# Output projection: order of the residual reload, the first weight splits and the residual update on the Vector engine

A Trainium2 kernel in raw Bass, reviewed for correctness before it was run.

## The reference

~~~python
import math
import numpy as np
import jax
import jax.numpy as jnp
from jax import lax
D_MODEL = 2048
BATCH = 1
SEQ = 512
DEPTH = 1
HEAD_DIM = 128
N_FOX_HEADS = 8
N_NSA_HEADS = 8
N_NSA_KV_HEADS = 2
NSA_GROUP = N_NSA_HEADS // N_NSA_KV_HEADS
FOX_WIDTH = N_FOX_HEADS * HEAD_DIM
NSA_WIDTH = N_NSA_HEADS * HEAD_DIM
NSA_KV_WIDTH = N_NSA_KV_HEADS * HEAD_DIM
MIX_WIDTH = FOX_WIDTH + NSA_WIDTH
N_BRANCH = 3
CMP_BLOCK = 32
CMP_STRIDE = 16
SEL_BLOCK = 64
N_SEL = 8
WINDOW = 512
Q_BLOCK = 128
N_BUCKETS = 32
MAX_DISTANCE = 128
D_FF = -(-(8 * D_MODEL) // (3 * 256)) * 256
N_MOD = 6
IN_SPLITS = (FOX_WIDTH, FOX_WIDTH, FOX_WIDTH, N_FOX_HEADS, NSA_WIDTH,
             N_BRANCH * NSA_KV_WIDTH, N_BRANCH * NSA_KV_WIDTH, N_BRANCH * N_NSA_HEADS)
IN_WIDTH = 3 * FOX_WIDTH + N_FOX_HEADS + NSA_WIDTH + 2 * N_BRANCH * NSA_KV_WIDTH + N_BRANCH * N_NSA_HEADS
SCALE = HEAD_DIM ** -0.5
EPS = 1e-6
NEG = -1e30
FORCE = 1e6
kernel_name = 'hymba_fox_nsa_adaln_block'
def rms_norm(x, gain):
    xf = x.astype(jnp.float32)
    y = xf * lax.rsqrt(jnp.mean(xf * xf, axis=-1, keepdims=True) + EPS)
    return (y * gain.astype(jnp.float32)).astype(x.dtype)
def masked_softmax(logits, valid):
    p = jax.nn.softmax(jnp.where(valid, logits, NEG), axis=-1)
    return jnp.where(valid, p, 0.0)
def t5_bucket(dist):
    n = jnp.maximum(dist, 0)
    max_exact = N_BUCKETS // 2
    nf = jnp.maximum(n, 1).astype(jnp.float32)
    large = max_exact + (jnp.log(nf / max_exact) / math.log(MAX_DISTANCE / max_exact)
                         * (N_BUCKETS - max_exact)).astype(jnp.int32)
    large = jnp.minimum(large, N_BUCKETS - 1)
    return jnp.where(n < max_exact, n, large)
def to_blocks(a):
    b, s = a.shape[:2]
    return jnp.moveaxis(a.reshape(b, s // Q_BLOCK, Q_BLOCK, *a.shape[2:]), 1, 0)
def from_blocks(a):
    nb, b, qb = a.shape[:3]
    return jnp.moveaxis(a, 0, 1).reshape(b, nb * qb, *a.shape[3:])
def forgetting_attention(q, k, v, f_logit, f_bias):
    b, s = q.shape[:2]
    log_f = jax.nn.log_sigmoid(f_logit.astype(jnp.float32) + f_bias.astype(jnp.float32))
    cum = jnp.cumsum(log_f, axis=1)
    cum_k = jnp.transpose(cum, (0, 2, 1))
    kpos = jnp.arange(s)
    def one_block(args):
        qb, cq, q0 = args
        qpos = q0 + jnp.arange(Q_BLOCK)
        logits = jnp.einsum('bqhd,bkhd->bhqk', qb, k).astype(jnp.float32) * SCALE
        logits = logits + jnp.transpose(cq, (0, 2, 1))[..., None] - cum_k[:, :, None, :]
        p = masked_softmax(logits, kpos[None, :] <= qpos[:, None])
        return jnp.einsum('bhqk,bkhd->bqhd', p.astype(v.dtype), v)
    starts = jnp.arange(s // Q_BLOCK, dtype=jnp.int32) * Q_BLOCK
    return from_blocks(lax.map(one_block, (to_blocks(q), to_blocks(cum), starts)))
def compress_blocks(kv, pos_emb, w1, w2):
    b, s = kv.shape[:2]
    n_cmp = (s - CMP_BLOCK) // CMP_STRIDE + 1
    idx = np.arange(n_cmp)[:, None] * CMP_STRIDE + np.arange(CMP_BLOCK)[None, :]
    blocks = kv[:, idx] + pos_emb[None, None, :, None, :]
    flat = jnp.transpose(blocks, (0, 1, 3, 2, 4)).reshape(b, n_cmp, N_NSA_KV_HEADS, CMP_BLOCK * HEAD_DIM)
    return jax.nn.silu(flat @ w1) @ w2
def selection_matrix(n_cmp, n_slc):
    r, q = SEL_BLOCK // CMP_STRIDE, CMP_BLOCK // CMP_STRIDE
    tgt = (r * np.arange(n_slc)[:, None, None] + np.arange(r)[None, :, None]
           - np.arange(q)[None, None, :]).reshape(n_slc, -1)
    return (np.arange(n_cmp)[:, None, None] == tgt[None]).sum(-1).astype(np.float32)
def native_sparse_attention(q, k_br, v_br, gates, k_gain, cmp_pos, cmp_w1, cmp_w2, rel_bias):
    b, s = q.shape[:2]
    hkv, grp = N_NSA_KV_HEADS, NSA_GROUP
    kc = rms_norm(compress_blocks(k_br[:, :, 0], cmp_pos[0], cmp_w1[0], cmp_w2[0]), k_gain[0])
    vc = compress_blocks(v_br[:, :, 0], cmp_pos[1], cmp_w1[1], cmp_w2[1])
    k_slc = rms_norm(k_br[:, :, 1], k_gain[1])
    k_win = rms_norm(k_br[:, :, 2], k_gain[2])
    n_cmp = kc.shape[1]
    n_slc = s // SEL_BLOCK
    top_n = min(N_SEL, n_slc)
    cmp_end = jnp.arange(n_cmp) * CMP_STRIDE + CMP_BLOCK - 1
    sel_m = jnp.asarray(selection_matrix(n_cmp, n_slc))
    ksb = k_slc.reshape(b, n_slc, SEL_BLOCK, hkv, HEAD_DIM).transpose(0, 3, 1, 2, 4)
    vsb = v_br[:, :, 1].reshape(b, n_slc, SEL_BLOCK, hkv, HEAD_DIM).transpose(0, 3, 1, 2, 4)
    pad = ((0, 0), (WINDOW, 0), (0, 0), (0, 0))
    kw = jnp.pad(k_win, pad)
    vw = jnp.pad(v_br[:, :, 2], pad)
    tb = rel_bias.reshape(N_BUCKETS, hkv, grp)
    b_ix = jnp.arange(b)[:, None, None, None]
    h_ix = jnp.arange(hkv)[None, None, :, None]
    blk_ids = jnp.arange(n_slc)
    def one_block(args):
        qb, gb, q0 = args
        qpos = q0 + jnp.arange(Q_BLOCK)
        qg = qb.reshape(b, Q_BLOCK, hkv, grp, HEAD_DIM)
        d_c = qpos[:, None] - cmp_end[None, :]
        s_c = jnp.einsum('bqhgd,bchd->bqhgc', qg, kc).astype(jnp.float32) * SCALE
        s_c = s_c + tb[t5_bucket(d_c)].transpose(0, 2, 3, 1)
        p_c = masked_softmax(s_c, (d_c >= 0)[:, None, None, :])
        o_c = jnp.einsum('bqhgc,bchd->bqhgd', p_c.astype(vc.dtype), vc)
        imp = jnp.einsum('bqhc,cj->bqhj', p_c.sum(axis=3), sel_m)
        cur = (qpos // SEL_BLOCK)[:, None]
        forced = (blk_ids[None, :] == 0) | (blk_ids[None, :] == cur) | (blk_ids[None, :] == cur - 1)
        imp = jnp.where(forced[None, :, None, :], FORCE, imp)
        imp = jnp.where((blk_ids[None, :] <= cur)[None, :, None, :], imp, -jnp.inf)
        top_s, top_i = lax.top_k(imp, top_n)
        ks = ksb[b_ix, h_ix, top_i].reshape(b, Q_BLOCK, hkv, top_n * SEL_BLOCK, HEAD_DIM)
        vs = vsb[b_ix, h_ix, top_i].reshape(b, Q_BLOCK, hkv, top_n * SEL_BLOCK, HEAD_DIM)
        spos = (top_i[..., None] * SEL_BLOCK + jnp.arange(SEL_BLOCK)).reshape(b, Q_BLOCK, hkv, -1)
        d_s = qpos[None, :, None, None] - spos
        valid_s = (d_s >= 0) & jnp.repeat(jnp.isfinite(top_s), SEL_BLOCK, axis=-1)
        s_s = jnp.einsum('bqhgd,bqhkd->bqhgk', qg, ks).astype(jnp.float32) * SCALE
        s_s = s_s + tb[t5_bucket(d_s), h_ix].transpose(0, 1, 2, 4, 3)
        p_s = masked_softmax(s_s, valid_s[:, :, :, None, :])
        o_s = jnp.einsum('bqhgk,bqhkd->bqhgd', p_s.astype(vs.dtype), vs)
        kwb = lax.dynamic_slice_in_dim(kw, q0, WINDOW + Q_BLOCK, axis=1)
        vwb = lax.dynamic_slice_in_dim(vw, q0, WINDOW + Q_BLOCK, axis=1)
        wpos = q0 - WINDOW + jnp.arange(WINDOW + Q_BLOCK)
        d_w = qpos[:, None] - wpos[None, :]
        valid_w = (d_w >= 0) & (d_w < WINDOW) & (wpos[None, :] >= 0)
        s_w = jnp.einsum('bqhgd,bkhd->bqhgk', qg, kwb).astype(jnp.float32) * SCALE
        s_w = s_w + tb[t5_bucket(d_w)].transpose(0, 2, 3, 1)
        p_w = masked_softmax(s_w, valid_w[:, None, None, :])
        o_w = jnp.einsum('bqhgk,bkhd->bqhgd', p_w.astype(vwb.dtype), vwb)
        g = gb.reshape(b, Q_BLOCK, hkv, grp, N_BRANCH)
        o = g[..., 0:1] * o_c + g[..., 1:2] * o_s + g[..., 2:3] * o_w
        return o.reshape(b, Q_BLOCK, N_NSA_HEADS, HEAD_DIM)
    starts = jnp.arange(s // Q_BLOCK, dtype=jnp.int32) * Q_BLOCK
    return from_blocks(lax.map(one_block, (to_blocks(q), to_blocks(gates), starts)))
def setup_inputs(seed: int = 0) -> dict:
    key = jax.random.key(seed)
    ks = jax.random.split(key, 20)
    nrm = lambda k, shape, sc: jax.random.normal(k, shape, jnp.float32) * sc
    gain = lambda k, shape: 1.0 + 0.02 * jax.random.normal(k, shape, jnp.float32)
    return {
        'x': nrm(ks[0], (BATCH, SEQ, D_MODEL), 1.0),
        'c': nrm(ks[1], (BATCH, D_MODEL), 1.0),
        'ada_w': nrm(ks[2], (DEPTH, D_MODEL, N_MOD * D_MODEL), 0.02),
        'ada_b': nrm(ks[3], (DEPTH, N_MOD * D_MODEL), 0.02),
        'norm1_gain': gain(ks[4], (DEPTH, D_MODEL)),
        'norm2_gain': gain(ks[5], (DEPTH, D_MODEL)),
        'w_in': nrm(ks[6], (DEPTH, D_MODEL, IN_WIDTH), D_MODEL ** -0.5),
        'fox_f_bias': jax.random.uniform(ks[7], (DEPTH, N_FOX_HEADS), jnp.float32, 1.0, 4.0),
        'fox_q_gain': gain(ks[8], (DEPTH, HEAD_DIM)),
        'fox_k_gain': gain(ks[9], (DEPTH, HEAD_DIM)),
        'nsa_q_gain': gain(ks[10], (DEPTH, HEAD_DIM)),
        'nsa_k_gain': gain(ks[11], (DEPTH, N_BRANCH, HEAD_DIM)),
        'nsa_cmp_pos': nrm(ks[12], (DEPTH, 2, CMP_BLOCK, HEAD_DIM), 0.1),
        'nsa_cmp_w1': nrm(ks[13], (DEPTH, 2, CMP_BLOCK * HEAD_DIM, HEAD_DIM), (CMP_BLOCK * HEAD_DIM) ** -0.5),
        'nsa_cmp_w2': nrm(ks[14], (DEPTH, 2, HEAD_DIM, HEAD_DIM), HEAD_DIM ** -0.5),
        'rel_bias': nrm(ks[15], (N_BUCKETS, N_NSA_HEADS), 0.1),
        'mix_out_gain': gain(ks[16], (DEPTH, MIX_WIDTH)),
        'w_out': nrm(ks[17], (DEPTH, MIX_WIDTH, D_MODEL), MIX_WIDTH ** -0.5),
        'ffn_w_gate': nrm(ks[18], (DEPTH, D_MODEL, D_FF), D_MODEL ** -0.5),
        'ffn_w_up': nrm(jax.random.fold_in(ks[18], 1), (DEPTH, D_MODEL, D_FF), D_MODEL ** -0.5),
        'ffn_w_down': nrm(ks[19], (DEPTH, D_FF, D_MODEL), D_FF ** -0.5),
    }
def reference(x, c, ada_w, ada_b, norm1_gain, norm2_gain, w_in, fox_f_bias, fox_q_gain, fox_k_gain,
              nsa_q_gain, nsa_k_gain, nsa_cmp_pos, nsa_cmp_w1, nsa_cmp_w2, rel_bias, mix_out_gain,
              w_out, ffn_w_gate, ffn_w_up, ffn_w_down):
    b, s = x.shape[:2]
    split_points = np.cumsum(IN_SPLITS)[:-1].tolist()
    for layer in range(DEPTH):
        mod = (jax.nn.silu(c) @ ada_w[layer] + ada_b[layer])[:, None, :]
        sh1, sc1, g1, sh2, sc2, g2 = jnp.split(mod, N_MOD, axis=-1)
        h = rms_norm(x, norm1_gain[layer]) * (1 + sc1) + sh1
        proj = h @ w_in[layer]
        fq, fk, fv, ff, nq, nk, nv, ng = jnp.split(proj, split_points, axis=-1)
        fq = rms_norm(fq.reshape(b, s, N_FOX_HEADS, HEAD_DIM), fox_q_gain[layer])
        fk = rms_norm(fk.reshape(b, s, N_FOX_HEADS, HEAD_DIM), fox_k_gain[layer])
        fv = fv.reshape(b, s, N_FOX_HEADS, HEAD_DIM)
        o_fox = forgetting_attention(fq, fk, fv, ff, fox_f_bias[layer])
        nq = rms_norm(nq.reshape(b, s, N_NSA_HEADS, HEAD_DIM), nsa_q_gain[layer])
        nk = nk.reshape(b, s, N_BRANCH, N_NSA_KV_HEADS, HEAD_DIM)
        nv = nv.reshape(b, s, N_BRANCH, N_NSA_KV_HEADS, HEAD_DIM)
        ng = jax.nn.sigmoid(ng.reshape(b, s, N_NSA_HEADS, N_BRANCH))
        o_nsa = native_sparse_attention(nq, nk, nv, ng, nsa_k_gain[layer], nsa_cmp_pos[layer],
                                        nsa_cmp_w1[layer], nsa_cmp_w2[layer], rel_bias)
        y = jnp.concatenate([
            rms_norm(o_fox.reshape(b, s, FOX_WIDTH), mix_out_gain[layer, :FOX_WIDTH]),
            rms_norm(o_nsa.reshape(b, s, NSA_WIDTH), mix_out_gain[layer, FOX_WIDTH:]),
        ], axis=-1)
        x = x + g1 * (y @ w_out[layer])
        h2 = rms_norm(x, norm2_gain[layer]) * (1 + sc2) + sh2
        ffn = (jax.nn.silu(h2 @ ffn_w_gate[layer]) * (h2 @ ffn_w_up[layer])) @ ffn_w_down[layer]
        x = x + g2 * ffn
    return x
_drawn_inputs = setup_inputs
def setup_inputs(seed=0):
    import zlib
    import numpy as np
    out = dict(_drawn_inputs(seed))
    spreads = {}
    factors = {'norm1_gain': 7.249,
     'norm2_gain': 4.745,
     'fox_q_gain': 8.0,
     'fox_k_gain': 8.0,
     'nsa_q_gain': 8.0,
     'nsa_k_gain': 8.0,
     'rel_bias': 6.188,
     'mix_out_gain': 5.473}
    for name, (base, spread) in spreads.items():
        noise = np.random.default_rng([zlib.crc32(name.encode()), seed]).standard_normal(out[name].shape)
        drawn = base * np.exp(spread * noise) if base else spread * noise
        out[name] = jnp.asarray(drawn.astype(out[name].dtype))
    for name, factor in factors.items():
        out[name] = (out[name] * factor).astype(out[name].dtype)
    return out
~~~

## The kernel before

This version deadlocked:

~~~text
DeadlockException: Deadlock detected!
simulate(): machine quiescent with 6 timeline(s) still parked — deadlock:
  core 0 I-10243: parked on SemWait { wait: SyncWait { sync_type: semaphore, id: 215, ant_name: Some("xT_in"), wait_mode: sem_ge_imm, wait_value: Some(16), wait_reg: None }, receive_overhead_ns: 11 }
  core 0 I-10805: parked on SemWait { wait: SyncWait { sync_type: semaphore, id: 96, ant_name: Some("barrier_Pool_Activation_PE_DVE_SP_gather"), wait_mode: sem_ge_imm, wait_value: Some(4), wait_reg: None }, receive_overhead_ns: 8 }
  core 0 I-4516: parked on SemWait { wait: SyncWait { sync_type: semaphore, id: 148, ant_name: Some("w_lo"), wait_mode: sem_ge_imm, wait_value: Some(89), wait_reg: None }, receive_overhead_ns: 12 }
  core 0 I-658: parked on SemWait { wait: SyncWait { sync_type: semaphore, id: 148, ant_name: Some("w_lo"), wait_mode: sem_ge_imm, wait_value: Some(89), wait_reg: None }, receive_overhead_ns: 0 }
  core 0 I-7818: parked on SemWait { wait: SyncWait { sync_type: semaphore, id: 149, ant_name: Some("w_used"), wait_mode: sem_ge_imm, wait_value: Some(89), wait_reg: None }, receive_overhead_ns: 8 }
  core 0 I-7820: parked on DeviceAcquire { device: Engine { engine: Activation, component: WAIT_STAGE }, role: OTHER, parts: DeviceParts { mask: 65535, mode: 0 } }
  Core 0: DVE waits for SP, SP waits for DVE.
  The program has branches, so an instruction said to be still to come may never run.
[cut]
~~~

Parts that the change does not touch are left out, as marked.

~~~python
from contextlib import ExitStack
import numpy as np
import concourse.bass as bass
from concourse import mybir
F32 = mybir.dt.float32
F32R = mybir.dt.float32r
BF16 = mybir.dt.bfloat16
ALU = mybir.AluOpType
ACT = mybir.ActivationFunctionType
AX = mybir.AxisListType
P = 128
S = 512
ST = S // P
D = 2048
KT = D // P
NH = 8
DFF = 5632
NBUCKET, MAXDIST = 32, 128
CB, CS = 32, 16
NCMP = (S - CB) // CS + 1
SCALE = P ** -0.5
EPS = 1e-6
NEG = -1e30
C_FQ, C_FV, C_FF, C_NQ, C_NK = 0, 2048, 3072, 3080, 4104
C_NV = C_NK + 768
C_NG = C_NV + 768
NSMALL = 32
CK = 2
CW = 512
NSTAGE, NW = 4, 2
GCH = KT // CK
G_OUT, G_FF = 11, 15
NFB = DFF // CW
NREV, NFWD = 640, 992
R_C, R_N1, R_N2, R_MIX, R_FQ, R_FK, R_NQ, R_NK = 0, 16, 32, 48, 64, 65, 66, 67
NPAR = 70
TS = (3, 2, 1, 0)
S_AT = {3: (0, 0), 2: (1, 0), 1: (2, 0), 0: (2, 256)}
T_AT = {0: (3, 0), 1: (4, 0), 3: (4, 384), 2: (5, 0)}
T_SB = {0: 0, 1: 512, 3: 896, 2: 1024}
P_SB = {3: 0, 2: 512, 1: 896, 0: 1152}
ADA_STEPS = 128
# ... lines 43 to 50 left out
def hybrid_layer(nc, A, out):
    with ExitStack() as ctx:
        base = (nc.sbuf_base + 63) // 64 * 64
        RH, RQ = base, base + 65536
        RW = RQ + 57344
        RX = RW + 32768
        RM = RX + 32768
        def at(name, shape, dt, offset):
            return nc.alloc_sbuf_tensor_at(name, shape, dt, offset=offset)
        def sem(name):
            return ctx.enter_context(nc.semaphore(name))
# ... lines 62 to 153 left out
        PS = ctx.enter_context(nc.psum_tensor("PS", [P, 8, S], F32))
        xT_d = nc.dram_tensor("xT_d", [P, KT * S], F32, kind="Internal").ap()
        line_d = nc.dram_tensor("line_d", [NH, NREV + NFWD], F32, kind="Internal").ap()
# ... lines 157 to 192 left out
        ssy_pe, ry_done = sem("ssy_pe"), sem("ry_done")
        xT_in, x1_sq, x1_acc = sem("xT_in"), sem("x1_sq"), sem("x1_acc")
        ssh_pe, rh_done, h2_t, h2_hi, h2_lo = sem("ssh_pe"), sem("rh_done"), sem("h2_t"), sem("h2_hi"), sem("h2_lo")
        g_hi, g_lo, pool_s = sem("g_hi"), sem("g_lo"), sem("pool_self")
# ... lines 197 to 214 left out
        NATURAL = (4, 5, 10)
        NORMED = (0, 1, 2, 3, 6, 7, 8)
# ... lines 217 to 241 left out
        UF = NH
# ... lines 243 to 256 left out
        def _(sp):
# ... lines 258 to 328 left out
            w_o_t = w_o.rearrange("(k p) n -> p k n", p=P)
            for g in range(G_OUT, G_FF):
                for j in range(GCH):
                    c = GCH * g + j
                    free_stage(c)
                    c0 = CW * (g - G_OUT)
                    sp.dma_start(stage[:, c % NSTAGE, :, :],
                                 w_o_t[:, CK * j:CK * j + CK, c0:c0 + CW]).then_inc(stage_in[c % NSTAGE], 16)
                if g == G_OUT:
                    sp.wait_ge(y_full, KT)
                    sp.dma_start(xT[:, :, :].rearrange("p k s -> p (k s)"), xT_d).then_inc(xT_in, 16)
            gate_w = A["ffn_w_gate"][0].rearrange("(k p) n -> p k n", p=P)
            up_w = A["ffn_w_up"][0].rearrange("(k p) n -> p k n", p=P)
# ... lines 342 to 371 left out
        def _(pe):
# ... lines 373 to 584 left out
            pe.wait_ge(ry_done, 2)
            for g in range(G_OUT, G_FF):
                gemm(GCH * g, bank(g, 0), uses(g), columns_tile,
                     before=(lambda k: pe.wait_ge(y_lo, k + 1)) if g == G_OUT else None)
            pe.wait_ge(x1_acc, KT)
            pe.wait_ge(bank_free[0], uses(16))
# ... lines 591 to 637 left out
        def _(act):
# ... lines 639 to 779 left out
            for k in range(KT):
# ... lines 781 to 783 left out
                if k == 1:
                    hi(GCH * G_OUT)
                    hi(GCH * G_OUT + 1)
            def square_x1(g):
                for t in range(4):
                    n = 4 * (g - G_OUT) + t
                    act.wait_ge(bank_free[bank(g, t)], uses(g + 2))
                    if n >= 2:
                        act.wait_ge(x1_acc, n - 1)
                    f(x1_sqt[:, n % 2, :], xT[:, n, :], ACT.Square).then_inc(x1_sq, 1)
            for g in range(G_OUT, G_FF):
                for j in range(2 if g == G_OUT else 0, GCH):
                    hi(GCH * g + j)
                    if g > G_OUT and j == 1:
                        square_x1(g - 1)
            c = GCH * G_FF
# ... lines 800 to 841 left out
        def _(dve):
# ... lines 843 to 880 left out
            for k in range(KT + 1):
# ... lines 882 to 888 left out
                if k >= 1:
                    dve.wait_ge(h_hi, k)
                    v.tensor_tensor(hlo[:, k - 1, :], xt0[:, k - 1, :], hhi[:, k - 1, :].bitcast(F32),
                                    ALU.subtract).then_inc(h_lo, 1)
            def lo(c):
                dve.wait_ge(w_hi, c + 1)
                v.tensor_tensor(wlo[:, c % NW, :, :], stage[:, c % NSTAGE, :, :], whi[:, c % NW, :, :].bitcast(F32),
                                ALU.subtract).then_inc(w_lo, 1)
            def lo_at(c, j):
                dve.wait_ge(w_hi, c + j + 1)
                v.tensor_tensor(wlo[:, j % NW, :, :], stage[:, j % NSTAGE, :, :], whi[:, j % NW, :, :].bitcast(F32),
                                ALU.subtract).then_inc(w_lo, 1)
            def ada(a):
                k, half = a % 32 // 2, a % 2
                part = acc[:, a // 32 % 2, 1024 * half:1024 * (half + 1)]
                dve.wait_ge(ada_in[a % 3], 16 * (a // 3 + 1))
                src = ada_ring[:, a % 3, :]
                if k == 0:
                    v.tensor_scalar(part, src, silu_c[:, 0:1], None, ALU.mult).then_inc(ada_acc, 1)
                else:
                    dve.wait_ge(ada_acc, a - 1)
                    v.scalar_tensor_tensor(out=part, in0=src, scalar=silu_c[:, k:k + 1], in1=part,
                                           op0=ALU.mult, op1=ALU.add).then_inc(ada_acc, 1)
            def tiles_out(g):
                for t in range(4):
                    await_tile(dve, g, t)
                    if g in NORMED:
                        v.tensor_scalar(tile_of(g, t), PS[:, bank(g, t), :], gain_of(g, t), None,
                                        ALU.mult).then_inc(evac, 1)
                    else:
                        v.tensor_copy(tile_of(g, t), PS[:, bank(g, t), :]).then_inc(bank_free[bank(g, t)], 1)
            def normalise(g):
                for t in range(4):
                    dve.wait_ge(r_done, normed_before(g) + t + 1)
                    v.tensor_tensor(tile_of(g, t), tile_of(g, t), rb[:, t, :], ALU.mult).then_inc(norm_done, 1)
            def project_in(g, first=0):
                for j in range(first, GCH):
                    lo(GCH * g + j)
                    for a in plan[g, j]:
                        ada(a)
                    if g not in (0, 6) and j == 1:
                        tiles_out(g - 1)
                    if g - 1 in NORMED and j == 6:
                        normalise(g - 1)
            lo(0)
            for a in plan[0, 0]:
                ada(a)
            lo(1)
            for a in plan[0, 1]:
                ada(a)
            dve.wait_ge(gates_e, 1)
            then(v.tensor_scalar(fl[0:NH, :], PS[0:NH, 6, :], fbias[:, :], None, ALU.add))
            dve.sem_inc(bank_free[6], 1)
            then(v.tensor_scalar(fa[:, :], fl[0:NH, :], -1.0, None, ALU.mult))
            v.tensor_tensor(fb[:, :], fl[0:NH, :], fa[:, :], ALU.max).then_inc(z_done, 1)
            dve.wait_ge(z_done, 1)
            then(v.tensor_scalar(fa[:, :], fl[0:NH, :], 0.0, None, ALU.min))
            dve.wait_ge(fexp, 2)
            then(v.tensor_tensor(fa[:, :], fb[:, :], fa[:, :], ALU.subtract))
            then(v.memset(fb[:, :], 1.0))
            then(v.tensor_tensor_scan(fl[0:NH, :], fb[:, :], fa[:, :], 0.0, ALU.mult, ALU.add))
            dve.wait_ge(sel_ready, 1)
            v.tensor_copy(cumb[0:NH, :], fl[0:NH, :]).then_inc(forget_ready, 1)
            dve.wait_ge(forget_ready, 1)
            then(v.tensor_tensor(fa[:, :], fl[0:NH, :], cumb[0:NH, :], ALU.subtract))
            then(v.tensor_copy(cumt[:, :], fa[:, :]))
            v.tensor_copy(cumb[32:32 + NH, :], cumt[:, :]).then_inc(forget_ready, 1)
            then(v.tensor_tensor(fa[:, :], fa[:, :], cumt[:, :], ALU.subtract))
            v.tensor_copy(cumb[64:64 + NH, :], fa[:, :]).then_inc(forget_ready, 1)
            then(v.tensor_scalar(fl2[:, :], fl2[:, :], 1.0, None, ALU.add))
            v.reciprocal(fl2[:, :], fl2[:, :]).then_inc(gates_ready, 1)
            project_in(0, 2)
            for g in range(1, 6):
                project_in(g)
            tiles_out(5)
            def modulation(n, first):
                dve.wait_ge(mod2_pe, n)
                then(v.tensor_tensor(mod[:, first:first + 2, :],
                                     PS[:, 7, 128:128 + 2 * KT].rearrange("p (c k) -> p c k", c=2),
                                     adab[:, KT * first:KT * (first + 2)].rearrange("p (c k) -> p c k", c=2), ALU.add))
            def score_tile(u, i, h):
                t = TS[i]
                b, c0 = S_AT[t]
                n = P * (t + 1)
                dve.wait_ge(s_pe, 4 * u + (i + 1 if i < 2 else 4))
                src = PS[:, b, c0:c0 + n]
                if u < UF:
                    v.tensor_reduce(nmax[:, t:t + 1], src, AX.X, ALU.max, negate=True).then_inc(s_max, 1)
                else:
                    p0 = P_SB[t]
                    v.tensor_tensor_reduce(out=prob[:, p0:p0 + n], in0=src, in1=rel[:, h, P * (3 - t):S],
                                           scale=-1.0, scalar=3e38, op0=ALU.add, op1=ALU.min,
                                           accum_out=nmax[:, t:t + 1]).then_inc(s_max, 1)
            def prob_tile(u, i, gate_of):
                t = TS[i]
                p0, n = parts(t)
                dve.wait_ge(s_exp, 4 * u + i + 1)
                then(v.reciprocal(rinv[:, t:t + 1], psum_row[:, t:t + 1]))
                v.tensor_scalar(prob[:, p0:p0 + n], prob[:, p0:p0 + n], rinv[:, t:t + 1], gate_of(t),
                                ALU.mult, ALU.mult if gate_of(t) is not None else ALU.bypass).then_inc(p_done, 1)
            def unit_scores(u, h, gate_of):
                score_tile(u, 0, h)
                score_tile(u, 1, h)
                prob_tile(u, 0, gate_of)
                score_tile(u, 2, h)
                score_tile(u, 3, h)
                prob_tile(u, 1, gate_of)
                prob_tile(u, 2, gate_of)
                prob_tile(u, 3, gate_of)
            def transposed_out(u):
                if u >= 1:
                    dve.wait_ge(pv_done, u)
                dve.wait_ge(t_pe, 4 * u + 2)
                v.tensor_copy(probT[:, T_SB[2]:T_SB[2] + 256], PS[:, 5, 0:256]).then_inc(t_dve, 1)
                dve.wait_ge(t_pe, 4 * u + 3)
                v.tensor_copy(probT[:, T_SB[1]:T_SB[1] + S], PS[:, 4, :]).then_inc(t_dve, 1)
            def sum_squares(n, dst):
                dve.wait_ge(o_sb, n + 1)
                if n % NH == 0:
                    v.tensor_copy(dst[:, :], o_sq[:, :]).then_inc(ss_acc, 1)
                else:
                    dve.wait_ge(ss_acc, n)
                    v.tensor_tensor(dst[:, :], dst[:, :], o_sq[:, :], ALU.add).then_inc(ss_acc, 1)
            unit_scores(0, 0, lambda t: None)
            dve.wait_ge(gates_pe, 1)
            dve.wait_ge(mod2_pe, 1)
            v.tensor_copy(gate[:, :, :], PS[:, 7, 0:ST * NSMALL].rearrange("p (t n) -> p t n", t=ST)).then_inc(gates_nat, 1)
            modulation(1, 2)
            dve.sem_inc(mod2_done, 1)
            for h in range(NH):
                transposed_out(h)
                if h + 1 < NH:
                    unit_scores(h + 1, h + 1, lambda t: None)
                if h >= 1:
                    sum_squares(h - 1, ssf)
            sum_squares(NH - 1, ssf)
            for g in range(6, 11):
                project_in(g)
            tiles_out(10)
            for b in range(2):
                for j in range(CB):
                    for kv in range(2):
                        src = nk[:, 4 + 2 * b + kv, j:j + CS * (NCMP - 1) + 1:CS]
                        last = v.tensor_scalar(unfold[:, b, j, NCMP * kv:NCMP * (kv + 1)], src,
                                               cpos[:, CB * b + j:CB * b + j + 1], None, ALU.add)
                last.then_inc(unf, 1)
            for b in range(2):
                dve.wait_ge(hid_exp, b + 1)
                then(v.tensor_scalar(hid2[:, b, :], hid2[:, b, :], 1.0, None, ALU.add))
                then(v.reciprocal(hid2[:, b, :], hid2[:, b, :]))
                v.tensor_tensor(hid[:, b, :], hid2[:, b, :], PS[:, b, 0:2 * NCMP], ALU.mult).then_inc(hid_done, 1)
            dve.wait_ge(kcv_pe, 1)
            kcs = PS[:, 2, 0:2 * NCMP].rearrange("p (h c) -> p h c", h=2)
            v.tensor_scalar(kc[:, :, 0:NCMP], kcs, par[:, R_NK:R_NK + 1], None, ALU.mult).then_inc(kc_copied, 1)
            dve.wait_ge(kc_r, 1)
            v.tensor_tensor(kc[:, :, 0:NCMP], kc[:, :, 0:NCMP], hid2[:, 1, :].rearrange("p (h c) -> p h c", h=2),
                            ALU.mult).then_inc(kc_ready, 1)
            dve.wait_ge(kcv_pe, 3)
            v.tensor_copy(vc[:, :, :], PS[0:NCMP, 3, 0:2 * P].rearrange("p (h d) -> p h d", h=2)).then_inc(vc_ready, 1)
            modulation(2, 4)
            then(v.scalar_tensor_tensor(out=mod[:, 4, :], in0=mod[:, 4, :], scalar=1.0, in1=par[:, R_N2:R_N2 + KT],
                                        op0=ALU.add, op1=ALU.mult))
            dve.sem_inc(mod2_done, 1)
            dve.wait_ge(flip_sb, NH)
            dve.wait_ge(consts, 1)
            def gate_at(h, branch):
                return lambda t: gate[:, t, NH + 3 * h + branch:NH + 3 * h + branch + 1]
            def cmp_probs(h):
                dve.wait_ge(sc_pe, h + 1)
                s = PS[:, 7, 0:ST * NSMALL].rearrange("p (t n) -> p t n", t=ST)[:, :, 0:NCMP]
                then(v.tensor_reduce(cmax[:, :], s, AX.X, ALU.max))
                if h >= 1:
                    dve.wait_ge(pct_pe, h)
                v.tensor_tensor(probc[:, :, 0:NCMP], s, cmax[:, :].unsqueeze(2).to_broadcast([P, ST, NCMP]),
                                ALU.subtract).then_inc(sc_sub, 1)
            def cmp_weights(h):
                dve.wait_ge(sc_exp, h + 1)
                then(v.tensor_reduce(csum[:, :], probc[:, :, 0:NCMP], AX.X, ALU.add))
                then(v.reciprocal(csum[:, :], csum[:, :]))
                then(v.tensor_tensor(csum[:, :], csum[:, :], gate[:, :, NH + 3 * h], ALU.mult))
                then(v.tensor_tensor(csum[:, :], csum[:, :], rowok[:, :], ALU.mult))
                v.tensor_tensor(probc[:, :, 0:NCMP], probc[:, :, 0:NCMP],
                                csum[:, :].unsqueeze(2).to_broadcast([P, ST, NCMP]), ALU.mult).then_inc(pc_done, 1)
            unit_scores(UF, 0, gate_at(0, 1))
            for h in range(NH):
                for win in range(2):
                    u = UF + 2 * h + win
                    transposed_out(u)
                    if win == 0:
                        unit_scores(u + 1, h, gate_at(h, 2))
                        cmp_probs(h)
                        if h >= 1:
                            sum_squares(UF + h - 1, ssn)
                    else:
                        cmp_weights(h)
                        if h + 1 < NH:
                            unit_scores(u + 1, h + 1, gate_at(h + 1, 1))
            sum_squares(2 * NH - 1, ssn)
            for k in range(KT + 1):
                if k < KT:
                    dve.wait_ge(ry_done, 1 if k < NH else 2)
                    y = fq[:, k, :] if k < NH else nq[:, k - NH, :]
                    v.scalar_tensor_tensor(out=y, in0=y, scalar=par[:, R_MIX + k:R_MIX + k + 1],
                                           in1=(ssf if k < NH else ssn)[:, :], op0=ALU.mult,
                                           op1=ALU.mult).then_inc(y_full, 1)
                if k >= 1:
                    y = fq[:, k - 1, :] if k - 1 < NH else nq[:, k - 1 - NH, :]
                    dve.wait_ge(y_hi, k)
                    v.tensor_tensor(hlo[:, k - 1, :], y, hhi[:, k - 1, :].bitcast(F32), ALU.subtract).then_inc(y_lo, 1)
            def x1_tiles(g):
                for t in range(4):
                    n = 4 * (g - G_OUT) + t
                    await_tile(dve, g, t)
                    v.scalar_tensor_tensor(out=xT[:, n, :], in0=PS[:, bank(g, t), :], scalar=mod[:, 2, n:n + 1],
                                           in1=xT[:, n, :], op0=ALU.mult, op1=ALU.add).then_inc(bank_free[bank(g, t)], 1)
                for n in range(4 * (g - G_OUT), 4 * (g - G_OUT) + 4):
                    dve.wait_ge(x1_sq, n + 1)
                    if n == 0:
                        v.tensor_copy(ssf[:, :], x1_sqt[:, 0, :]).then_inc(x1_acc, 1)
                    else:
                        dve.wait_ge(x1_acc, n)
                        v.tensor_tensor(ssf[:, :], ssf[:, :], x1_sqt[:, n % 2, :], ALU.add).then_inc(x1_acc, 1)
            dve.wait_ge(xT_in, 16)
            for g in range(G_OUT, G_FF):
                for j in range(GCH):
                    lo(GCH * g + j)
                    if g > G_OUT and j == 1:
                        x1_tiles(g - 1)
            c = GCH * G_FF
            lo(c)
            lo(c + 1)
            x1_tiles(G_FF - 1)
            dve.wait_ge(rh_done, 1)
            for k in range(KT + 1):
                if k < KT:
                    if k >= 4:
                        dve.wait_ge(h2_lo, k - 3)
                    v.scalar_tensor_tensor(out=h2t[:, k % 4, :], in0=xT[:, k, :], scalar=mod[:, 4, k:k + 1],
                                           in1=ssf[:, :], op0=ALU.mult, op1=ALU.mult).then_inc(h2_t, 1)
                if k >= 1:
                    dve.wait_ge(h2_hi, k)
                    v.scalar_tensor_tensor(out=hlo[:, k - 1, :], in0=h2t[:, (k - 1) % 4, :], scalar=mod[:, 3, k - 1:k],
                                           in1=hhi[:, k - 1, :].bitcast(F32), op0=ALU.add,
                                           op1=ALU.subtract).then_inc(h2_lo, 1)
            def silu_times_up(i, c):
                for t in range(4):
                    await_ff(dve, t, 3 * (G_FF + 1) + 18 * i, c + GCH)
                    v.tensor_tensor(gfull[:, t, :], PS[:, t, :], silu_g[:, t, :], ALU.mult).then_inc(bank_free[t], 1)
            def low_of_g(i):
                for t in range(4):
                    dve.wait_ge(g_hi, 4 * i + t + 1)
                    v.tensor_tensor(glo[:, t, :], gfull[:, t, :], ghi[:, t, :].bitcast(F32),
                                    ALU.subtract).then_inc(g_lo, 1)
            def down_out(dg, tiles, chunks):
                for t in range(4):
                    n = 4 * dg + t
                    await_ff(dve, t, tiles + 3 * dg, chunks + 2 * dg + 2)
                    b = 4 * (dg % 2) + t
                    v.scalar_tensor_tensor(out=xT[:, n, :], in0=PS[:, b, :], scalar=mod[:, 5, n:n + 1],
                                           in1=xT[:, n, :], op0=ALU.mult, op1=ALU.add).then_inc(bank_free[b], 1)
            for j in range(2, GCH + 2):
                lo(c + j)
            with dve.Fori(0, NFB - 1) as i:
                at_i = c + GCH + 3 * GCH * i
                for j in range(2, 3 * GCH + 2):
                    lo_at(at_i, j)
                    if j == GCH + 1:
                        silu_times_up(i, at_i)
                    if j == GCH + 3:
                        low_of_g(i)
                    if j > 2 * GCH + 2 and j % 2 == 1:
                        down_out((j - 2 * GCH - 3) // 2, 3 * (G_FF + 3) + 18 * i, at_i + 2 * GCH)
            n = NFB - 1
            at_n = c + GCH + 3 * GCH * n
            for j in range(2, GCH):
                lo(at_n + j)
            lo(at_n + GCH)
            lo(at_n + GCH + 1)
            silu_times_up(n, at_n)
            low_of_g(n)
            for j in range(2, GCH + 2):
                if j < GCH:
                    lo(at_n + GCH + j)
                if j % 2 == 1:
                    down_out((j - 3) // 2, 3 * (G_FF + 2) + 18 * n, at_n + GCH)
        @block.gpsimd
        def _(pool):
            g = nc.gpsimd
            done = [0]
            def then(ins):
                done[0] += 1
                ins.then_inc(pool_s, 1)
                pool.wait_ge(pool_s, done[0])
            then(g.memset(ident[:, :], 0.0))
            then(g.affine_select(out=ident[:, :], in_=ident[:, :], pattern=[[-1, P]], compare_op=ALU.not_equal,
                                 fill=1.0, base=0, channel_multiplier=1))
            for f, n in ((flip, P), (flipc, NCMP)):
                then(g.memset(f[:, :], 0.0))
                then(g.affine_select(out=f[:, :], in_=f[:, :], pattern=[[1, n]], compare_op=ALU.not_equal,
                                     fill=1.0, base=1 - n, channel_multiplier=1))
            then(g.memset(ones[:, :], 1.0))
            then(g.memset(eps[:, :], EPS))
            then(g.memset(relb[NBUCKET:NBUCKET + 1, :], NEG))
            then(g.tensor_copy(identb[:, :], ident[:, :]))
            then(g.memset(maskb[:, :], 0.0))
            then(g.affine_select(out=maskb[:, :], in_=maskb[:, :], pattern=[[-1, P]], compare_op=ALU.is_ge,
                                 fill=NEG, base=0, channel_multiplier=1))
            then(g.memset(rowok[:, :], 1.0))
            g.affine_select(out=rowok[:, 0:1], in_=rowok[:, 0:1], pattern=[[0, 1]], compare_op=ALU.is_ge,
                            fill=0.0, base=-(CB - 1), channel_multiplier=1).then_inc(consts, 1)
            pool.wait_ge(small_pe, 1)
            then(g.memset(cumb[:, :], 0.0))
            then(g.memset(sel[:, :, :], 0.0))
            for q in range(3):
                last = g.affine_select(out=sel[:, :, :], in_=sel[:, :, :], pattern=[[-1, NH], [0, P]],
                                       compare_op=ALU.not_equal, fill=1.0, base=-32 * q, channel_multiplier=1)
                if q < 2:
                    then(last)
            last.then_inc(sel_ready, 1)
_INS = ['x', 'c', 'ada_w', 'ada_b', 'norm1_gain', 'norm2_gain', 'w_in', 'fox_f_bias', 'fox_q_gain', 'fox_k_gain',
        'nsa_q_gain', 'nsa_k_gain', 'nsa_cmp_pos', 'nsa_cmp_w1', 'nsa_cmp_w2', 'rel_bias', 'mix_out_gain', 'w_out',
        'ffn_w_gate', 'ffn_w_up', 'ffn_w_down']
def bucket_onehot():
    d = np.concatenate([S - 1 - np.arange(NREV), np.arange(NFWD) - (S - 1)])
    exact = NBUCKET // 2
    n = np.maximum(d, 1).astype(np.float64)
    large = exact + (np.log(n / exact) / np.log(MAXDIST / exact) * (NBUCKET - exact)).astype(np.int64)
    b = np.where(d < exact, d, np.minimum(large, NBUCKET - 1))
    b = np.where(d < 0, NBUCKET, b)
    return (np.arange(NBUCKET + 1)[:, None] == b[None, :]).astype(np.float32)
def kernel(**inputs):
    import concourse.bacc as bacc
    from concourse.bass_utils import run_bass_kernel_spmd
    nc = bacc.Bacc("TRN2", target_bir_lowering=False, num_devices=1)
    arrays, aps = {}, {}
    given = {name: np.ascontiguousarray(inputs[name]) for name in _INS}
    given["bucket_onehot"] = bucket_onehot()
    for name, a in given.items():
        arrays[f"in_{name}"] = a
        aps[name] = nc.dram_tensor(f"in_{name}", a.shape, mybir.dt.from_np(a.dtype), kind="ExternalInput").ap()
    out = nc.dram_tensor("out_0", (1, S, D), F32, kind="ExternalOutput").ap()
    hybrid_layer(nc, aps, out)
    r = run_bass_kernel_spmd(nc, [arrays], core_ids=[0])
    return r.results[0]["out_0"]
~~~

## The change

The change removes a circular wait between the Vector engine and the SP queue at the start of the output projection. The wait for the reloaded residual `xT` moves into `x1_tiles`, the only place where the Vector engine reads it there, so the low-part splits of the `w_out` weight chunks can run before the reload arrives. The first two splits, chunks 88 and 89, are also issued inside the loop that normalises `y`. This matches the Scalar engine, which already rounds those two chunks early, and lets TensorE start while the later `y` tiles are still being prepared.

~~~diff
--- before.py
+++ after.py
@@ -1094,9 +1094,13 @@
                 if k >= 1:
                     y = fq[:, k - 1, :] if k - 1 < NH else nq[:, k - 1 - NH, :]
                     dve.wait_ge(y_hi, k)
                     v.tensor_tensor(hlo[:, k - 1, :], y, hhi[:, k - 1, :].bitcast(F32), ALU.subtract).then_inc(y_lo, 1)
+                if k == 3:
+                    lo(GCH * G_OUT)
+                    lo(GCH * G_OUT + 1)
             def x1_tiles(g):
+                dve.wait_ge(xT_in, 16)
                 for t in range(4):
                     n = 4 * (g - G_OUT) + t
                     await_tile(dve, g, t)
                     v.scalar_tensor_tensor(out=xT[:, n, :], in0=PS[:, bank(g, t), :], scalar=mod[:, 2, n:n + 1],
@@ -1107,11 +1111,10 @@
                         v.tensor_copy(ssf[:, :], x1_sqt[:, 0, :]).then_inc(x1_acc, 1)
                     else:
                         dve.wait_ge(x1_acc, n)
                         v.tensor_tensor(ssf[:, :], ssf[:, :], x1_sqt[:, n % 2, :], ALU.add).then_inc(x1_acc, 1)
-            dve.wait_ge(xT_in, 16)
             for g in range(G_OUT, G_FF):
-                for j in range(GCH):
+                for j in range(2 if g == G_OUT else 0, GCH):
                     lo(GCH * g + j)
                     if g > G_OUT and j == 1:
                         x1_tiles(g - 1)
             c = GCH * G_FF
~~~

## The check

The check is the build for the chip, then a run in the instruction-level simulator with its race detector on. The run must end, and the outputs must be finite and agree with the reference within bounds. The ways it can end:

A. it passes
B. a data race: two accesses to the same memory (SBUF, PSUM or DRAM) that nothing orders, a PSUM bank conflict among them
C. a semaphore race: a wait that different increments can meet, or an increment or clear that is not ordered with a wait and can change what the wait sees
D. deadlock or hang: instructions wait on each other for ever, whether the build finds the cycle, the simulator stops, or the run times out
E. NaN or inf turns up in an output or on the way
F. wrong values: finite, but they differ from the reference by more than the check allows
G. a read of memory that was never written or still holds another tile's data, or an access out of bounds
H. the build refuses the kernel: no space, an operand or instruction that the hardware rules do not allow, or a check of the builder such as low-precision accumulation
I. the chip stops the program with an error

## The review, before the run

**The old cycle.** `GCH` is 8 and `G_OUT` is 11, so the first `w_out` chunk is 88. SP fills the four stage slots with 88 to 91, then `free_stage(92)` needs `w_lo >= 89`, as the parked wait shows. SP issues the `xT` load only after chunk 95. DVE sat on `xT_in >= 16` before `lo(88)`. The new code runs `lo(88)` without that wait, so this cycle is cut.

**Deadlock, y loop.** ACT runs `hi(88)` and `hi(89)` at its `k == 1`, after the second rounded tile. DVE reaches the new lines at `k == 3`, after `dve.wait_ge(y_hi, 3)`. That third increment follows ACT's `hi(89)`, so `w_hi >= 89` and `>= 90` are already met. ACT needs only `y_full` 1 and 2 to reach those calls, and DVE has issued four by then. The hidden waits in `hi` also passed in the earlier run, because ACT was parked on `w_used >= 89`, which fits `hi(90)`.

**Deadlock, the rest of group 11.**
- `lo(88)` and `lo(89)` free stage slots 0 and 1, so SP loads 92 and 93.
- PE consumes 88 once `w_lo >= 89` and the `y_lo` waits hold. `hi(90)` then runs, then `lo(90)`, and `free_stage(94)` sees `w_lo >= 91`.
- Chunk 95 needs `w_lo >= 92`, that is `lo(91)`. SP then waits for `y_full` 16, which the y loop gives without needing any later chunk, and issues the `xT` load.
- DVE meets `xT_in` only after `lo(97)`. SP issues the load before chunk 96, so the load is already issued by then.
- ACT enters `square_x1(11)` after `hi(97)`, which matches DVE's position. PE can finish group 11 without either of them.

**Counts.** The loop now starts at `range(2 if g == G_OUT else 0, GCH)`. Chunks 88 and 89 are split once each, and `w_lo` still rises in chunk order. The condition `g > G_OUT and j == 1` never used group 11's skipped trips. `xT_in` gets one DMA increment of 16, and the four repeated waits are harmless.

**Weight buffers.** `lo(88)` writes `wlo[:, 0]`, last used for chunk 86. `hi(c)` appears to wait for `w_used >= c-1`, and `lo` waits for `w_hi`, so PE's read is ordered transitively. Slot `stage[:, 0]` is refilled only after `w_lo >= 89`, which follows both ACT's and DVE's reads.

**xT.** Each `x1_tiles` call waits for the load before the in-place update. ACT's square waits for `bank_free` from that update, so its read is also behind the DMA. The load itself waits for all 16 `y_full` increments. Those follow the last `sum_squares` and `ry_done` 2, hence the last attention reads of whatever shared the `RX` region.

**x1 sums.** `x1_sqt` has two slots. ACT waits for `x1_acc >= n-1` before writing slot `n % 2`, which proves tile n-2 was added. DVE's chain on `ssf` waits for its own `x1_acc`. ACT needs `x1_acc` only from n = 2, after DVE has left the tile loop, so there is no circular wait.

**FFN handover.** `lo(120)`, `lo(121)` and `x1_tiles(14)` keep their order. The `h2t` ring of four waits for `h2_lo >= k-3`, and `rh_done` stands before the rewrite of `hlo`. In the rolled loop, at_i starts at 128 and steps by 24, so `j % NW` and `j % NSTAGE` name the right slots.

**Numerics.** No arithmetic changes. All eight selection blocks are chosen at this length and the window covers the sequence, so treating both branches as dense causal attention is right. Shapes and dtypes of the moved calls are as before.

**Least trusted place.** The `xT` reload now actually executes. Its ordering against the spill to `xT_d` and against aliases of `RX` lies partly in omitted lines. The y_full wait and the residual's early eviction make an order plausible. Code after the old deadlock, notably the FFN, was also not reached by that run.

Chances: A 0.79, B 0.07, C 0.02, D 0.05, E 0.01, F 0.03, G 0.01, H 0.01, I 0.01.

Forecast: A

## The result

The version passed the check.

## Why

**The old cycle, in code order.** On DVE, `dve.wait_ge(xT_in, 16)` stood before the loop whose first instruction is `lo(88)` (`GCH` 8 times `G_OUT` 11). On SP, the loop over chunks 88 to 95 stands before `sp.dma_start(xT..., xT_d).then_inc(xT_in, 16)`. With `NSTAGE` 4, chunk 92 reuses the slot of chunk 88 and needs the 89th `w_lo`, which is `lo(88)`. DVE therefore waited for a load that SP issues later, and SP waited for a split that DVE issues later. The earlier run shows both parked waits, `xT_in` at 16 and `w_lo` at 89, and the tool says "DVE waits for SP, SP waits for DVE."

**What cuts it.** The wait now opens `x1_tiles`, first called for group 11 after `lo(97)`. Chunk 95 needs `w_lo >= 92`, given by `lo(91)`. SP then needs `y_full` 16, which DVE's `y` loop gives before `lo(90)`. SP issues the `xT` load before chunk 96, so DVE cannot get past `lo(96)` until that load has been issued.

The early splits alone would not have been enough. With the wait left before the loop, `lo(88)` and `lo(89)` free chunks 92 and 93, but chunk 94 needs `w_lo >= 91`, and `lo(90)` would still stand behind the wait. By this count the cycle returns two chunks later (not run). Moving the wait alone breaks the cycle by the same count (not run).

**The place of the early splits.** At `k == 3` DVE has issued four `y_full` increments and passed `dve.wait_ge(y_hi, 3)`. ACT issues `hi(88)` and `hi(89)` in its trip `k == 1`. If each ACT trip rounds one tile and increments `y_hi` once (those lines are left out), the third `y_hi` comes after both. At `k == 0` only one `y_full` exists. If ACT's second trip needs the second one, DVE would wait on `w_hi` in `lo(88)` and never give it (not run).

**The counts.** `range(2 if g == G_OUT else 0, GCH)` keeps one split per chunk. Leaving it at `range(GCH)` would run chunks 88 and 89 twice. `w_lo` would then run two ahead, and SP could refill `stage[:, 0]` after the first `lo(88)` while the second still reads it (not run).

**The residual.** Each `x1_tiles` waits for all 16 counts of the only DMA shown on `xT_in` before it updates `xT` in place. ACT squares a tile only after `bank_free` from that update. Without the moved wait, no wait on `xT_in` would stand before DVE's read (not run). The four waits on the same value are harmless, since no clear of `xT_in` is visible.

**Weight slots.** `lo(88)` writes `wlo[:, 0]`, last used by chunk 86. The parked `w_used >= 89` fits `hi(90)`, so `hi(c)` appears to wait for `c - 1` uses. By that rule `hi(88)` follows PE's use of chunk 86, and `lo(88)` follows `hi(88)` through `w_hi`.

**What the evidence leaves unsettled.** The pass covers the reload, the four groups and the feed-forward code that the earlier run never reached. It does not show how `xT_d` was filled or what shares the `RX` region, because those lines are left out. It also does not show whether the early splits save time.

## On a chip

Nothing shown ran on a chip. The wait on `xT_in` does not depend on simulated timing: one DMA is shown to use it and DVE waits for the full 16, which is the only count that the Trainium skill ("DMA: Bandwidth & Descriptors") takes to mean that all data has landed. Left open are real timing and the error of ScalarE's table functions, which the Trainium skill ("ScalarE: Activation LUTs") measures in many ULP for `exp` and `sqrt`; nothing shown says whether the simulator models that error.

## The review in hindsight

The forecast was right. The deciding step was to follow SP past the first blocked chunk: "Chunk 95 needs `w_lo >= 92`, that is `lo(91)`", and then that DVE meets `xT_in` "only after `lo(97)`" while "SP issues the load before chunk 96". That shows the new wait lies behind its producer, where stopping at "so this cycle is cut" would have checked chunk 92 only.

The review did not separate the two edits. Counting chunk 94 against `w_lo >= 91` shows that the early splits alone would have kept the deadlock, so the moved wait is the repair.

One sentence is looser than the code: "ACT needs `x1_acc` only from n = 2, after DVE has left the tile loop". For n = 4 and 5 the needed counts, 3 and 4, come from the previous group's sums. The conclusion stands, because DVE's visible tile loop waits for nothing that ACT's squares produce.

Its least trusted place, the reload and the aliases of `RX`, was a fair choice, since the ordering there lies partly in omitted lines.

## What to carry to other kernels

When a wait is moved to break a deadlock, list both engines' instructions in order and count every ring slot up to the producer of the awaited value, not only the first parked one. Here a ring of four stage slots stood between SP and its load, so freeing two slots would by count have moved the block from chunk 92 to chunk 94. When a step is pulled forward out of a loop, check that the loop skips it, because semaphore counts and slot reuse both rest on one increment per chunk.
